# A change to a kernel

A Trainium2 kernel in raw Bass. Each change is traced through the code before it is run; then its result is given, and at the end why.

## The inputs

From the reference program:

~~~python
D_MODEL = 1024
BATCH = 1
SEQ = 256
DEPTH = 2
N_MIXERS = 2
N_POOL_LAYERS = (DEPTH + 1) // 2
N_MOBA_LAYERS = DEPTH // 2
POOL_WINDOWS = (2, 4, 8, 16)
N_POOL_GROUPS = len(POOL_WINDOWS)
POOL_GROUP = D_MODEL // N_POOL_GROUPS
HEAD_DIM = 64
N_HEADS = D_MODEL // HEAD_DIM
MOBA_BLOCK = 256
MOBA_TOPK = 3
Q_CHUNK = 128
NUM_BUCKETS = 32
MAX_DISTANCE = 1024
D_FF = 4 * D_MODEL
EPS = 1e-6
DEPTH_2 = 1
D_CONV = 1024
CONV_K = 31
D_RNN = 1280
LRU_HEADS = 16
LRU_BLOCK = D_RNN // LRU_HEADS
LRU_CONV_K = 4
LRU_C = 8.0
D_FF_2 = ((int(math.ceil(8 * D_MODEL / 3)) + 255) // 256) * 256
IN_SPLITS = (2 * D_CONV, D_RNN, D_RNN, D_MODEL, D_MODEL)
D_IN = sum(IN_SPLITS)
_drawn_inputs = setup_inputs
def setup_inputs(seed=0):
    out = dict(first_inputs(seed))
    for name, value in second_inputs(seed + 1).items():
        if name != "x":
            out[name + "_2"] = value
    return out
def setup_inputs(seed=0):
    import zlib
    import numpy as np
    out = dict(_drawn_inputs(seed))
    spreads = {}
    factors = {'norm_mix': 7.384,
     'norm_mlp': 3.835,
     'pool_scale': 3.608,
     'norm1_g_2': 4.959,
     'b_in_2': 3.388,
     'conv_dw_b_2': 12.495,
     'conv_ln_g_2': 142.965,
     'conv_ln_b_2': 132.477,
     'conv_b_out_2': 92.867,
     'lru_conv_b_2': 12.586,
     'lru_ba_2': 55.546,
     'lru_bx_2': 46.045,
     'norm2_g_2': 17.816,
     'norm_f_g_2': 23.239}
    for name, (base, spread) in spreads.items():
        noise = np.random.default_rng([zlib.crc32(name.encode()), seed]).standard_normal(out[name].shape)
        drawn = base * np.exp(spread * noise) if base else spread * noise
        out[name] = __import__('jax').numpy.asarray(drawn.astype(out[name].dtype))
    for name, factor in factors.items():
        out[name] = (out[name] * factor).astype(out[name].dtype)
    return out
~~~

## The kernel

This version passes the check below. Parts that the changes do not touch are left out, as marked.

~~~python
from contextlib import ExitStack, contextmanager
import math
import numpy as np
import concourse.bass as bass
from concourse import mybir
ALU = mybir.AluOpType
ACT = mybir.ActivationFunctionType
AX = mybir.AxisListType
F32 = mybir.dt.float32
F32R = mybir.dt.float32r
P = 128
SEQ = 256
D = 1024
DC = D // P
# ... lines 15 to 20 left out
TAPS, RTAPS = 31, 4
UT = 8
PAIR = 2 * UT * P
RAW = 4
HL = 4
LINE, HALF = 128, 16
ROW = 288
HI_LEAD = 4
LO_LEAD = 3
PHASES = [("pool", 2, 8), ("up0", 32, 32), ("down0", 32, 8), ("qkv", 24, 24), ("o", 8, 8),
# ... lines 31 to 33 left out
GLU_SPLIT = 8
WHOLE = ("rg", "gb", "ga", "lru")
ACT_READS = ("rg", "gates", "gb", "ga")
U0, B0, T0, A0, NATIVE = {}, {}, {}, {}, set()
# ... lines 38 to 40 left out
        U0[name], B0[name], T0[name], A0[name] = units, tiles, by_vector, by_scalar
# ... lines 42 to 52 left out
N_PAIRS = N_UNITS // 2
# ... lines 54 to 59 left out
SC1, SH1, G1, SC2, SH2, G2 = range(6)
MOD_ORDER = (1, 0, 2, 4, 3, 5)
MODS = 48
MOD_FIRST = 20
MOD_POOL = 16
# ... lines 65 to 71 left out
VEC = {}
def _columns():
    at = 0
# ... lines 75 to 78 left out
        VEC[name] = at
        at += k
    return at
NVEC = _columns()
# ... lines 83 to 101 left out
TAPS_AT["gb"][-1] = LAST_TAPS
GATE_AT = [(n * GATE_UNITS // len(GATES),
# ... lines 104 to 113 stand in the diff
        def sb(name, shape, dt=F32, where=ctx):
            return where.enter_context(nc.sbuf_tensor(name, shape, dt))
        def sem(name):
            return ctx.enter_context(nc.semaphore(name))
        def half_line(name, where=ctx):
            where.enter_context(nc.sbuf_tensor(f"{name}_half_line", [P, HALF], F32, align_bytes=LINE))
        raw = sb("raw", [P, RAW, PAIR])
# ... lines 121 to 130 left out
        vec = sb("vec", [P, NVEC])
        modv = sb("modv", [P, 96])
        gain = sb("gain", [P, 4, DC])
        gate0 = sb("gate0", [P, DC])
# ... lines 135 to 140 stand in the diff
        newt = sb("newt", [P, 2, SEQ])
        acc = sb("acc", [P, SEQ])
        acc2 = sb("acc2", [P, SEQ])
        sq = sb("sq", [P, 2, SEQ])
# ... lines 145 to 151 stand in the diff
        sb2 = sb("sb2", [P, 2, SEQ], F32, first)
        with ExitStack() as part:
# ... lines 154 to 209 left out
        banks = [ctx.enter_context(nc.psum_tensor(f"bank{b}", [P, 512], F32)) for b in range(8)]
        row_banks, col_banks, stat_bank = (banks[4], banks[6]), (banks[5], banks[7]), banks[6]
        s_bank, t_bank, o_bank = banks[6], banks[7], banks[3]
        landed = [sem(f"landed{k}") for k in range(RAW)]
        hi_done = sem("hi_done")
        lo_done = sem("lo_done")
        pe_units = sem("pe_units")
# ... lines 217 to 222 stand in the diff
        x_in_s, vec_in, small_in, inv_in = sem("x_in_s"), sem("vec_in"), sem("small_in"), sem("inv_in")
        consts = sem("consts")
# ... lines 225 to 230 left out
        var_done = sem("var_done")
# ... lines 232 to 283 left out
        def col(name, k, n=1):
            return vec[:, VEC[name] + k:VEC[name] + k + n]
        def loop_units(eng, name, step, end=None):
            n = PHASES[[p[0] for p in PHASES].index(name)][1] if end is None else end
            full = n // 8
            if full > 1:
                with eng.Fori(0, full) as i:
                    for j in range(8):
                        step(i, j)
                tail = range(8 * full, n)
            else:
                tail = range(n)
            for v in tail:
                step(v // 8, v % 8)
# ... lines 298 to 307 left out
        def freed(name, v):
            v -= 4
            if v < 0:
                at = [p[0] for p in PHASES].index(name) - 1
# ... lines 312 to 318 left out
        def one(i, k=1):
            return bass.ds(i, k) if not isinstance(i, int) else slice(i, i + k)
        def chunk(t, i, w=SEQ):
            return t[:, one(i), 0:w].rearrange("p a n -> p (a n)")
        def reverse(t):
            step, count = t.ap[0]
            return bass.AP(t.tensor, t.offset + P - 1, [[step, count], [P, 2], [-1, P]])
        block = ctx.enter_context(nc.Block())
        @block.sync
        def _(sp):
# ... lines 329 to 336 stand in the diff
                    sp.wait_ge(lo_done, 2 * (p - RAW) + 2 - base)
                elif p >= RAW and 2 * (p - RAW) in NATIVE:
                    sp.wait_ge(pe_units, 2 * (p - RAW) + 2)
                elif p >= RAW:
                    sp.wait_ge(lo_done, splits(2 * (p - RAW) + 1))
                sp.dma_start(raw[:, s, :], weights[one(p)].rearrange("a p n -> p (a n)")).then_inc(landed[s], 16)
            for q in range(4):
                piece(q, q)
            sp.dma_start(rbx[0:32, :], rel_bias).then_inc(small_in, 16)
            sp.dma_start(bkt[:], buckets).then_inc(small_in, 16)
# ... lines 347 to 367 stand in the diff
                for seg, base in ((slice(0, 128), 128), (slice(128, 384), 0)):
                    src = bass.AP(scratch.tensor, base + 2 * 384 * a,
                                  [[1, P], [384, 2], [1, seg.stop - seg.start]])
                    sp.dma_start(toep[:, a % 2, :, seg], src).then_inc(toep_in[a % 2], 16)
# ... lines 372 to 390 stand in the diff
                    pair(4 * i + p0 + s, (p0 + s) % RAW)
            p1 = p0 + RAW * loops
            p0 = N_PAIRS - (N_PAIRS - (max(NATIVE) + 1) // 2 - RAW) // RAW * RAW
            for p in range(p1, p0):
                pair(p, p % RAW)
            with sp.Fori(0, (N_PAIRS - p0) // RAW) as i:
                for s in range(RAW):
# ... lines 398 to 403 left out
        def _(pool):
# ... lines 405 to 412 left out
            pool.wait_ge(pe_units, U0["glu"])
# ... lines 414 to 416 left out
        def _(pe):
            def product(dst, slot, s, r_hi, r_lo, start, stop):
                hi = w_hi[:, slot, s * P:(s + 1) * P]
                lo = w_lo[:, slot, s * P:(s + 1) * P]
                pe.matmul(dst, hi, r_hi, start=start, stop=False, skip_group_check=True)
                pe.matmul(dst, hi, r_lo, start=False, stop=False, skip_group_check=True)
                return pe.matmul(dst, lo, r_hi, start=False, stop=stop, skip_group_check=True)
# ... lines 424 to 458 stand in the diff
            pe.wait_ge(consts, 8)
# ... lines 460 to 472 stand in the diff
                for mi in range(4):
# ... lines 474 to 477 left out
                    for kk in range(2):
                        k = 2 * (m // 2) + kk
                        mm = product(out_bank("pool", m)[:, 0:SEQ], v % HL, 2 * mi + kk, pool_hi[:, k, :], pool_lo[:, k, :],
# ... lines 481 to 490 stand in the diff
                    pe.wait_ge(tile_read, T0[name] + 8 * i + j - 2)
# ... lines 492 to 495 left out
                dst = out_bank(name, 8 * i + j if name == "qkv" else j)
                for k in range(DC):
                    if j == 0 and ready is not None:
# ... lines 499 to 511 stand in the diff
                dst = out_bank(name, j // 4)
                if j % 4 == 0:
                    pe.wait_ge(tile_read, 2 * i + (T0[name] + j // 4 - 1))
                for s in range(UT):
                    k = 8 * (j % 4) + s
                    if j < 4:
                        pe.wait_ge(hid_lo_done, base + k + 1)
# ... lines 519 to 543 stand in the diff
                pe.wait_ge(qkv_done, 3 * a + 2)
                if 2 * a + e:
                    pe.wait_ge(logit_done, 2 * a + e)
                else:
                    pe.wait_ge(var_done, 3)
# ... lines 549 to 558 left out
            def turn(a, e):
# ... lines 560 to 564 left out
                for b in range(3):
                    mm = pe.transpose(t_bank[:, b * P:(b + 1) * P], probn[:, e, b * P:(b + 1) * P], ident[:])
                mm.then_inc(pt_done, 1)
            def weigh(a):
# ... lines 569 to 571 left out
                for e in range(2):
                    dst = o_bank[64 * e:64 * e + 64, :]
                    pe.matmul(dst[:, 0:256], vtok[:, a % 2, 64 * e:64 * e + 64], pT[:, e, 0:256], start=True, stop=False,
                              skip_group_check=True)
                    mm = pe.matmul(dst[:, 128:256], vtok[:, a % 2, 128 + 64 * e:192 + 64 * e], pT[:, e, 256:384],
                                   start=False, stop=True, skip_group_check=True)
                mm.then_inc(pv_done, 1)
            def o_part(j, chunks):
                unit_ready("o", 0, j)
                pe.wait_ge(tile_read, T0["o"] + max(0, j - 3))
                for k in chunks:
                    pe.wait_ge(o_lo_done, k + 1)
                    mm = product(out_bank("o", j)[:, 0:SEQ], (U0["o"] + j) % HL, k, o_hi[:, k, :], o_lo[:, k, :], k == 0, k == DC - 1)
                    if k == DC - 1:
                        mm.then_inc(pe_units, 1)
            pe.wait_ge(tile_read, T0["qkv"])
            pe.wait_ge(shift_done, 2)
            for j in range(DC + 2):
                a = j - 1
                for part in range(3):
                    v = 3 * j + part
                    if j < DC:
                        whole("qkv", v // 8, v % 8, xg_hi, xg_lo, SEQ + 2, (xg_lo_done, 8))
                    if v == 0:
                        stats((acc_done, 17), acc)
                    if part == 0:
                        if 0 <= a < DC:
# ... lines 599 to 606 stand in the diff
                            o_part(0, (6,))
                            o_part(1, (6,))
                            o_part(2, range(0, 7))
                    if part == 1:
                        if 0 <= a < DC:
                            scores(a, 1)
                        if 1 <= a <= DC:
# ... lines 614 to 631 stand in the diff
                at = U0[name] + v
                slot = (at // 2) % RAW
                pe.wait_ge(landed[slot], 16 * (at // 8 + 1))
                pe.wait_ge(*freed(name, v))
                for k in range(DC):
                    mm = pe.matmul(out_bank(name, v)[:, 0:SEQ], raw[:, slot, ((at % 2) * UT + k) * P:((at % 2) * UT + k + 1) * P],
                                   src[:, k, 0:SEQ], start=k == 0, stop=k == DC - 1)
                mm.then_inc(pe_units, 1)
# ... lines 640 to 717 left out
            for v in range(11, 22):
                unit_ready("w2", 0, v)
                for s in range(UT):
                    m, k = LAST_TILES[UT * (v - 11) + s]
                    mm = product(banks[m][:, 0:SEQ], (U0["w2"] + v) % HL, s, f_hi[:, k, :], f_lo[:, k, :], k == 0, k == F2C - 1)
                mm.then_inc(pe_units, 1)
            stats((acc_done, 53), acc, dst=banks[0])
        @block.scalar
        def _(act):
            def split(name, i, j):
                at = U0[name] + j + HI_LEAD
                if isinstance(i, int) and (8 * i + at >= N_UNITS or 8 * i + at in NATIVE):
                    return
                slot = (at // 2) % RAW
                act.wait_ge(landed[slot], 16 * i + 16 * (at // 8 + 1))
                if not isinstance(i, int) or 8 * i + at >= HL:
# ... lines 734 to 748 stand in the diff
            act.wait_ge(x_in_s, 16)
# ... lines 750 to 776 stand in the diff
                if gains is not None:
                    act.activation(chunk(xg_hi, m), chunk(x, m), ACT.Copy, scale=gains(m)).then_inc(xg_hi_done, 1)
# ... lines 779 to 783 left out
            def col_at(name, m):
                return vec[:, bass.ds(m + VEC[name], 1)] if not isinstance(m, int) else col(name, m)
            def gain_at(n):
                return lambda m: gain[:, n, one(m)]
            act.wait_ge(gain_done, 2)
            for m in range(DC):
                act.wait_ge(tile_read, m + 1)
                if m >= 2:
# ... lines 792 to 800 stand in the diff
                act.wait_ge(tile_read, 8 * i + (T0[name] + j + 1))
                base = 0 if name == "up0" else 32
# ... lines 803 to 829 stand in the diff
                act.activation(prob[:, e, 128:384], logit[:, e, 128:384], ACT.Exp, bias=smx[:, e, 3:4],
                               accum_out=smx[:, e, 5:6]).then_inc(exp_done, 1)
            def copy_pt(a, e):
# ... lines 833 to 835 left out
                act.activation(pT[:, e, :], t_bank[:, 0:384], ACT.Copy).then_inc(pt_copied, 1)
            for j in range(DC + 2):
                a = j - 1
                for part in range(3):
                    v = 3 * j + part
                    if j < DC:
                        if v == 0:
                            root(3)
                        act.wait_ge(tile_read, T0["qkv"] + v + 1)
# ... lines 845 to 849 left out
                        act.activation(reverse(qT[:, j % 2, :]) if part == 0 else (kT, vT)[part - 1][:, j % 2, :],
# ... lines 851 to 864 stand in the diff
                        if 1 <= a <= DC:
                            act.wait_ge(pv_done, a)
                            act.activation(o_hi[:, a - 1, :].rearrange("p (b n) -> p b n", b=2), reverse(o_bank[:, 0:SEQ]), ACT.Copy).then_inc(o_hi_done, 1)
                        if 0 <= a < DC:
                            copy_pt(a, 0)
                    if j < DC:
# ... lines 871 to 878 stand in the diff
            loop_units(act, "down1", lambda i, j: down("down1", i, j, 3, lambda m: gain1[:, one(m)]))
            def activate(name, n, k, dst, func, b):
                act.wait_ge(tile_read, T0[name] + n + 1)
                act.activation(dst, ab[:, n % 2, 0:SEQ], func, bias=col("b_in", b)).then_inc(z_done, 1)
            def activate_psum(name, n, dst, func, b):
                act.wait_ge(pe_units, U0[name] + n + 1)
                act.activation(dst, out_bank(name, n)[:, 0:SEQ], func, bias=col("b_in", b)).then_inc(act_read, 1)
            def xb_high(m):
                act.wait_ge(xb_done, m + 1)
                act.activation(act_hi[:, m, :], rx[:, m, RTAPS - 1:], ACT.Copy).then_inc(act_hi_done, 1)
# ... lines 889 to 1007 left out
        def _(ve):
# ... lines 1009 to 1013 left out
            def split(name, i, j):
                at = U0[name] + j + LO_LEAD
# ... lines 1016 to 1028 left out
            def variance(n, nv, src):
                ve.wait_ge(stat_mm, n)
                ve.tensor_scalar(var[:], src[:, 0:SEQ], 1.0 / D, EPS, ALU.mult, ALU.add).then_inc(var_done, 1)
            def norm(n, nv, dst, src=stat_bank):
                variance(n, nv, src)
                rsqrt(nv, dst)
# ... lines 1035 to 1050 stand in the diff
                src = modv[:, at:at + DC].rearrange("p (c a) -> p c a", a=1).broadcast_to((P, DC, 2))
                link(ve.tensor_copy(xg_hi[:, :, SEQ:SEQ + 2], src))
                ve.tensor_tensor(xg_lo[:, :, SEQ:SEQ + 2], src, xg_hi[:, :, SEQ:SEQ + 2].bitcast(F32), ALU.subtract).then_inc(shift_done, 1)
            ve.wait_ge(x_sq, 1)
            ve.tensor_reduce(acc[:], over_chunks(h_pad[:, :, 16:]), AX.X, ALU.add).then_inc(stat_in, 1)
# ... lines 1056 to 1066 left out
            link(ve.tensor_scalar(sp[:, 4, :], col("lam", 0, RC), -1.0, 0.0, ALU.mult, ALU.max))
            link(ve.tensor_tensor(sp[:, 5, :], sp[:, 5, :], sp[:, 4, :], ALU.add))
            link(ve.tensor_scalar(sp[:, 6, :], sp[:, 5, :], -8.0, None, ALU.mult))
            link(ve.tensor_scalar(sp[:, 7, :], sp[:, 5, :], 8.0, None, ALU.mult))
            link(ve.tensor_tensor(gain1[:], col("norm_final", 0, DC), col("norm1", 0, DC), ALU.mult))
# ... lines 1072 to 1077 stand in the diff
            make_gain(0, 8 * SC1, col("norm_mix", 0, DC))
            mod_group(1)
# ... lines 1080 to 1124 left out
            def up(name, i, j):
                base = 0 if name == "up0" else 32
                ve.wait_ge(pe_units, 8 * i + (U0[name] + j + 1))
                ve.tensor_tensor(ab[:, j % 2, :], out_bank(name, j)[:, 0:SEQ + 2], rstd[:], ALU.mult).then_inc(tile_read, 1)
                split(name, i, j)
                t = 8 * i + j
                ve.wait_ge(sq2_done, 8 * i + (base + j + 1))
                ve.tensor_copy(chunk(hid_hi, t), sb2[:, j % 2, :]).then_inc(hid_hi_done, 1)
# ... lines 1133 to 1147 stand in the diff
                    ve.memset(acc2[:], 0.0).then_inc(acc2_done, 1)
            def residual(name, i, j, gate):
                m = 2 * i + j
                dst, src = chunk(x, m), out_bank(name, j)[:, 0:SEQ]
                if gate is None:
                    ve.tensor_tensor(dst, src, dst, ALU.add).then_inc(tile_read, 1)
                else:
                    g = modv[:, gate + m:gate + m + 1] if isinstance(m, int) else modv[:, bass.ds(m + gate, 1)]
                    ve.scalar_tensor_tensor(dst, src, g, dst, ALU.mult, ALU.add).then_inc(tile_read, 1)
            def finish(name, n, i, j, gains):
                m = 2 * i + j
                if gains is not None:
                    ve.wait_ge(xg_hi_done, 2 * i + (8 * n + j + 1))
                    src = xg_hi[:, one(m), 0:SEQ].rearrange("p a n -> p (a n)")
                    dst = xg_lo[:, one(m), 0:SEQ].rearrange("p a n -> p (a n)")
# ... lines 1163 to 1166 left out
                if name == "down1":
                    ve.wait_ge(acc2_done, 2 * i + (j + 1))
                    ve.tensor_tensor(acc2[:], acc2[:], sq[:, 1, :], ALU.add).then_inc(acc2_done, 1)
                ve.tensor_tensor(acc[:], acc[:], sq[:, 0 if name == "down1" else j % 2, :], ALU.add).then_inc(acc_done, 1)
            def down(name, n, i, j, gate, gains):
                if j % 4 < 3:
                    split(name, i, j)
                else:
                    ve.wait_ge(pe_units, 8 * i + (U0[name] + j + 1))
                    residual(name, i, j // 4, gate)
# ... lines 1177 to 1195 stand in the diff
                ve.wait_ge(score_done, h + 1)
                ve.scalar_tensor_tensor(logit[:, e, :], s_bank[:, 0:384], float(HD) ** -0.5, toep[:, a % 2, e, :],
                                        ALU.mult, ALU.add).then_inc(logit_done, 1)
                ve.wait_ge(logit_done, h + 1)
                ve.tensor_reduce(smx[:, e, 0:1], logit[:, e, 0:128], AX.X, ALU.max)
                ve.tensor_reduce(smx[:, e, 1:2], logit[:, e, 128:384], AX.X, ALU.max).then_inc(max_done, 1)
# ... lines 1202 to 1208 left out
            for j in range(DC + 2):
                a = j - 1
                for part in range(3):
# ... lines 1212 to 1215 left out
                    if j < DC:
                        if v == 0:
                            norm(3, 3, rstd[:, 0:SEQ])
                        ve.wait_ge(pe_units, U0["qkv"] + v + 1)
                        if v >= 2:
                            ve.wait_ge(qkv_done, v - 1)
                        ve.tensor_tensor(ab[:, v % 2, :], out_bank("qkv", v)[:, 0:SEQ + 2], rstd[:], ALU.mult).then_inc(tile_read, 1)
                        split("qkv", v // 8, v % 8)
                    if part == 0 and 0 <= a < DC:
                        logits(a, 0)
                    if part == 1:
# ... lines 1227 to 1234 stand in the diff
                        if 1 <= a <= DC:
# ... lines 1236 to 1242 stand in the diff
            clear(2)
            for j in range(8):
                ve.wait_ge(pe_units, U0["o"] + j + 1)
                residual("o", 0, j, 48 + 8 * G1)
# ... lines 1247 to 1257 stand in the diff
                ve.wait_ge(pe_units, U0[name] + v + 1)
                ve.tensor_tensor(ab[:, v % 2, 0:SEQ], out_bank(name, v)[:, 0:SEQ], rstd[:, 0:SEQ], ALU.mult).then_inc(tile_read, 1)
# ... lines 1260 to 1266 left out
            def low(n, m, src, ready):
                ve.wait_ge(*ready)
# ... lines 1269 to 1272 left out
            def taps(n0, n1):
                for n in range(n0, min(n1, LAST_TAPS)):
                    pair, k, m = n // (2 * (TAPS - 1)), n % (2 * (TAPS - 1)) // 2 + 1, n % 2
# ... lines 1276 to 1513 left out
    b_mod = inputs["b_mod"].reshape(2, 6, D)[:, list(MOD_ORDER)]
# ... lines 1515 to 1545 left out
~~~

## The check

Each version is built for the chip and then run in the instruction-level simulator with its race detector on. The run must end, and the outputs must be finite and agree with the reference within bounds. A version can fail by a data race, a semaphore race, a deadlock, NaN or inf, wrong values, a read of memory that it has not written, or a refusal by the build. The simulator fills memory that was never written with NaN and refuses most reads of bytes that still belong to an earlier tile.

## Change 1, to the kernel above

~~~diff
--- before.py
+++ after.py
@@ -104,10 +104,13 @@
             n - sum(t * GATE_UNITS // len(GATES) < n * GATE_UNITS // len(GATES) for t in range(len(GATES))))
            for n in range(len(GATES))]
 GATE_DONE = [GATE_AT[n][0] for n, g in enumerate(GATES) if g[4]]
-def mod_slot(q):
-    return q % 4 if q < MOD_FIRST else q % 2
-def mod_landed(q):
-    return 16 * sum(mod_slot(r) == mod_slot(q) for r in range(q + 1))
+ROWS = 4
+GROUPS = MODS // ROWS
+MOD_AT = {("up0", 8): 5, ("up0", 24): 6, ("down0", 8): 7, ("down0", 24): 8, ("qkv", 6): 9, ("qkv", 18): 10, ("up1", 8): 11}
+COLS_AT = {("up0", 10): 5, ("up0", 26): 6, ("down0", 10): 7, ("down0", 26): 8, ("qkv", 10): 9, ("qkv", 22): 10, ("up1", 10): 11}
+PIECES_AFTER = {5: 2, 6: 11, 7: 19, 8: 27, 9: 35, 10: 42, 11: 48}
+def pieces_after(p):
+    return [ROWS * g + p - first for g, first in PIECES_AFTER.items() if 0 <= p - first < ROWS]
 def build(nc, weights, w_mod, x_in, vectors, rel_bias, buckets, inv_count, identity, out):
     scratch = nc.dram_tensor("bias_by_distance", [HEADS, 384], F32, kind="Internal").ap()
     with ExitStack() as ctx:
@@ -135,6 +138,7 @@
         gain1 = sb("gain1", [P, DC])
         ones = sb("ones", [P, P])
         ident = sb("ident", [P, P])
+        pick = sb("pick", [P, ROWS])
         rstd = sb("rstd", [P, SEQ + 2])
         rstd1 = sb("rstd1", [P, SEQ])
         var = sb("var", [P, SEQ])
@@ -145,7 +149,7 @@
         ab = sb("ab", [P, 2, SEQ + 2])
         sp = sb("sp", [P, 8, RC])
         first = ExitStack()
-        cz = sb("cz", [P, DC, 32], F32, first)
+        cz = sb("cz", [P, DC, 64], F32, first)
         mod_raw = sb("mod_raw", [P, 4, DC * SEQ], F32, first)
         mod_row = sb("mod_row", [P, 2, SEQ], F32, first)
         ub = sb("ub", [P, 2, SEQ], F32, first)
@@ -217,6 +221,7 @@
         tile_read = sem("tile_read")
         mod_in = [sem(f"mod_in{k}") for k in range(4)]
         mod_rows = sem("mod_rows")
+        pick_done = sem("pick_done")
         mod_copied = sem("mod_copied")
         mod_cols = sem("mod_cols")
         mod_read = sem("mod_read")
@@ -329,8 +334,8 @@
             sp.dma_start(x[:], x_in).then_inc(x_in_s, 16)
             sp.dma_start(vec[:], vectors).then_inc(vec_in, 16)
             def piece(q, s):
-                if not isinstance(q, int) or q >= 4:
-                    sp.wait_ge(mod_rows, q - (3 if isinstance(q, int) and q < MOD_FIRST else 1))
+                if q >= 4:
+                    sp.wait_ge(mod_rows, q - 3)
                 sp.dma_start(mod_raw[:, s, :], w_mod[one(q)].rearrange("a p n -> p (a n)")).then_inc(mod_in[s], 16)
             def pair(p, s, base=0):
                 if not isinstance(p, int):
@@ -347,21 +352,19 @@
             sp.dma_start(ident[:], identity).then_inc(small_in, 16)
             sp.dma_start(invc[:], bass.AP(inv_count.tensor, 0, [[0, P], [SEQ, 4], [1, SEQ]])).then_inc(inv_in, 16)
             for q in range(4, 12):
-                piece(q, mod_slot(q))
+                piece(q, q % 4)
                 if q == 7:
                     pair(0, 0)
             sp.wait_ge(bias_cp, 1)
             sp.dma_start(scratch, bydist[:]).then_inc(bias_out, 16)
             for q in range(12, MOD_FIRST):
-                piece(q, mod_slot(q))
-            def mlp_loads(i):
-                for s in range(4):
-                    pair(4 * i + 1 + s, (1 + s) % RAW)
-                    if s >= 2:
-                        piece(2 * i + MOD_FIRST + s - 2, s - 2)
-            mlp_loads(0)
-            with sp.Fori(1, 8) as i:
-                mlp_loads(i)
+                piece(q, q % 4)
+            def pair_and_pieces(p):
+                pair(p, p % RAW)
+                for q in pieces_after(p):
+                    piece(q, q % 4)
+            for p in range(1, U0["qkv"] // 2):
+                pair_and_pieces(p)
             def toeplitz(a):
                 if a >= 2:
                     sp.wait_ge(logit_done, 2 * (a - 2) + 2)
@@ -372,19 +375,15 @@
             sp.wait_ge(bias_out, 16)
             p0 = U0["qkv"] // 2
             for n in range(12):
-                pair(p0 + n, (p0 + n) % RAW)
+                pair_and_pieces(p0 + n)
                 if n == 3:
                     sp.wait_ge(pe_units, U0["qkv"])
                 for a in range(DC):
                     if n == max(3, min(11, (3 * a + 1) // 2 + 1)):
                         toeplitz(a)
-                for q in range(DC):
-                    if n == max(1, (3 * q - 2) // 2 + 1):
-                        piece(36 + q, q % 2)
-            for a in range(4):
-                pair(p0 + 12 + a, (p0 + 12 + a) % RAW)
-                piece(44 + a, a % 2)
-            p0 += 16
+            for a in range(8):
+                pair_and_pieces(p0 + 12 + a)
+            p0 += 20
             loops = (U0["glu"] // 2 - p0) // RAW
             with sp.Fori(0, loops) as i:
                 for s in range(RAW):
@@ -424,35 +423,35 @@
             def unit_ready(name, i, j):
                 pe.wait_ge(hi_done, count_of(name, i, j))
                 pe.wait_ge(lo_done, count_of(name, i, j))
-            def rows(q, s, ready):
-                pe.wait_ge(mod_in[s], ready)
-                if isinstance(q, int) and q < MOD_FIRST:
-                    if q == 1:
-                        pe.wait_ge(var_done, 1)
-                    if q >= 2:
-                        pe.wait_ge(mod_copied, q - 1)
-                else:
-                    pe.wait_ge(mod_copied, q)
-                row_bank = row_banks[q % 2 if isinstance(q, int) and q < MOD_FIRST else 0]
+            def rows(q):
+                g, r = q // ROWS, q % ROWS
+                pe.wait_ge(mod_in[q % 4], 16 * (q // 4 + 1))
+                if r == 0 and g == 1:
+                    pe.wait_ge(var_done, 1)
+                if r == 0 and g >= 2:
+                    pe.wait_ge(mod_copied, g - 1 if q < MOD_FIRST else g)
+                row_bank = row_banks[g % 2 if q < MOD_FIRST else 0]
                 for k in range(DC):
-                    g = k % 4
-                    mm = pe.matmul(row_bank[32 * g:32 * g + 32, 0:SEQ], cz[:, k, :], mod_raw[:, s, SEQ * k:SEQ * (k + 1)],
-                                   start=k < 4, stop=k >= 4, tile_position=(0, 32 * g))
+                    c = k % 4
+                    mm = pe.matmul(row_bank[32 * c:32 * c + 32, 0:SEQ], cz[:, k, 31 - r:63 - r],
+                                   mod_raw[:, q % 4, SEQ * k:SEQ * (k + 1)], start=r == 0 and k < 4, stop=r == ROWS - 1 and k >= 4,
+                                   tile_position=(0, 32 * c), skip_group_check=True)
                 mm.then_inc(mod_rows, 1)
-            def cols(q, s):
-                pe.wait_ge(mod_copied, q + 1)
-                if isinstance(q, int) and q < MOD_FIRST:
-                    g = q // 4
-                    dst, at = col_banks[g % 2], 2 * (q % 4)
-                    if g >= 2:
-                        pe.wait_ge(mod_read, g - 1)
-                else:
-                    dst, at = col_banks[0], 0
-                    pe.wait_ge(mod_read, q - (MOD_FIRST - 5))
+            def cols(g):
+                pe.wait_ge(mod_copied, g + 1)
+                if g >= 2:
+                    pe.wait_ge(mod_read, g - 1 if g < MOD_FIRST // ROWS else g)
+                dst = col_banks[g % 2 if g < MOD_FIRST // ROWS else 0]
                 for half in range(2):
-                    mm = pe.matmul(dst[:, at + half:at + half + 1], mod_row[:, s, half * P:(half + 1) * P],
-                                   ones[:, 0:1], start=True, stop=True)
+                    mm = pe.matmul(dst[:, ROWS * half:ROWS * half + ROWS], mod_row[:, g % 2, half * P:(half + 1) * P],
+                                   pick[:], start=True, stop=True)
                 mm.then_inc(mod_cols, 1)
+            def mod_work(name, v):
+                if (name, v) in MOD_AT:
+                    for r in range(ROWS):
+                        rows(ROWS * MOD_AT[name, v] + r)
+                if (name, v) in COLS_AT:
+                    cols(COLS_AT[name, v])
             def stats(ready, src, at=0, dst=stat_bank):
                 pe.wait_ge(*ready)
                 pe.matmul(dst[:, at:at + SEQ], ones[:], src[:], start=True, stop=True).then_inc(stat_mm, 1)
@@ -460,13 +459,14 @@
             pe.wait_ge(c_act, 1)
             stats((stat_in, 1), acc)
             for q in range(MOD_POOL):
-                rows(q, q % 4, mod_landed(q))
+                rows(q)
                 if q == 3:
                     pe.wait_ge(small_in, 48)
                     pe.matmul(banks[0][0:HEADS, 0:384], rbx[:], bkt[:], start=True, stop=True).then_inc(bias_mm, 1)
-                if q:
-                    cols(q - 1, (q - 1) % 2)
-            cols(MOD_POOL - 1, (MOD_POOL - 1) % 2)
+                    pe.wait_ge(pick_done, 1)
+                if q % ROWS == 0 and q:
+                    cols(q // ROWS - 1)
+            cols(MOD_POOL // ROWS - 1)
             pe.wait_ge(bias_cp, 1)
             for v in range(2):
                 unit_ready("pool", 0, v)
@@ -481,10 +481,8 @@
                                      kk == 0, kk == 1)
                 mm.then_inc(pe_units, 1)
             for q in range(MOD_POOL, MOD_FIRST):
-                rows(q, q % 4, mod_landed(q))
-                if q > MOD_POOL:
-                    cols(q - 1, (q - 1) % 2)
-            cols(MOD_FIRST - 1, (MOD_FIRST - 1) % 2)
+                rows(q)
+            cols(MOD_FIRST // ROWS - 1)
             def whole(name, i, j, r_hi, r_lo, n, ready=None):
                 unit_ready(name, i, j)
                 if name == "qkv":
@@ -499,13 +497,6 @@
                         pe.wait_ge(ready[0], ready[1] + k + 1)
                     mm = product(dst[:, 0:n], (U0[name] + j) % HL, k, r_hi[:, k, 0:n], r_lo[:, k, 0:n], k == 0, k == DC - 1)
                 mm.then_inc(pe_units, 1)
-            def with_piece(i, j, base):
-                if j % 4 == 2:
-                    rows(2 * i + (MOD_FIRST + base + j // 4), j // 4, 16 * i + (landed_base(j // 4) + 16 + 16 * (base // 2)))
-                if j % 4 == 3:
-                    cols(2 * i + (MOD_FIRST + base + j // 4), j // 4)
-            def landed_base(s):
-                return 16 * sum(mod_slot(q) == s for q in range(MOD_FIRST))
             def down(name, i, j):
                 unit_ready(name, i, j)
                 base = 0 if name == "down0" else 32
@@ -519,25 +510,31 @@
                     mm = product(dst[:, 0:SEQ], (U0[name] + j) % HL, s, hid_hi[:, k, :], hid_lo[:, k, :], k == 0, k == FFC - 1)
                 mm.then_inc(pe_units, 1)
                 if name == "down0":
-                    with_piece(i, j, 8)
+                    mod_work(name, 8 * i + j)
             def first_down(name):
                 pe.wait_ge(tile_read, T0[name])
-                loop_units(pe, name, lambda i, j: down(name, i, j))
+                if name == "down0":
+                    for v in range(32):
+                        down(name, v // 8, v % 8)
+                else:
+                    loop_units(pe, name, lambda i, j: down(name, i, j))
             def up_phase(name):
                 pe.wait_ge(tile_read, T0[name])
                 sums = (acc_done, 8 if name == "up0" else 26)
                 pe.wait_ge(shift_done, 1 if name == "up0" else 3)
                 def step(i, j):
                     whole(name, i, j, xg_hi, xg_lo, SEQ + 2, (xg_lo_done, 0 if name == "up0" else 16))
-                    if name == "up0":
-                        with_piece(i, j, 0)
-                for j in range(8):
-                    step(0, j)
-                    if j == 0:
+                    if isinstance(i, int):
+                        mod_work(name, 8 * i + j)
+                unrolled = 32 if name == "up0" else 16
+                for v in range(unrolled):
+                    step(v // 8, v % 8)
+                    if v == 0:
                         stats(sums, acc)
-                with pe.Fori(1, 4) as i:
-                    for j in range(8):
-                        step(i, j)
+                if name == "up1":
+                    with pe.Fori(2, 4) as i:
+                        for j in range(8):
+                            step(i, j)
             up_phase("up0")
             first_down("down0")
             def scores(a, e):
@@ -599,8 +596,8 @@
                             scores(a, 0)
                         if 1 <= a <= DC:
                             turn(a - 1, 1)
-                        if j <= DC:
-                            rows(36 + j, j % 2, mod_landed(36 + j))
+                        if j < DC:
+                            mod_work("qkv", v)
                         if j == DC:
                             o_part(0, range(0, 6))
                         if j == DC + 1:
@@ -614,18 +611,14 @@
                             weigh(a - 1)
                         if 0 <= a < DC:
                             values(a)
-                        if j <= DC:
-                            cols(36 + j, j % 2)
+                        if j < DC:
+                            mod_work("qkv", v)
                         if j == DC:
                             o_part(1, range(0, 6))
                     if part == 2 and 0 <= a < DC:
                         turn(a, 0)
             for j in range(8):
                 o_part(j, (7,) if j < 3 else range(DC))
-                if j % 2 == 0 and j < 6:
-                    rows(45 + j // 2, (j // 2 + 1) % 2, mod_landed(45 + j // 2))
-                if j % 2 == 1 and j < 6:
-                    cols(45 + j // 2, (j // 2 + 1) % 2)
             up_phase("up1")
             first_down("down1")
             def native(name, v, src):
@@ -734,15 +727,15 @@
                     act.wait_ge(pe_units, 8 * i + at - HL + 1)
                 act.activation(w_hi[:, at % HL, :], raw[:, slot, (at % 2) * UT * P:(at % 2 + 1) * UT * P],
                                ACT.Copy).then_inc(hi_done, 1)
-            def mod_copy(q, s):
-                act.wait_ge(mod_rows, q + 1)
-                if not isinstance(q, int) or q >= 2:
-                    act.wait_ge(mod_cols, q - 1)
-                row_bank = row_banks[q % 2 if isinstance(q, int) and q < MOD_FIRST else 0]
-                act.activation(mod_row[:, s, :], row_bank[:, 0:SEQ], ACT.Copy).then_inc(mod_copied, 1)
-            def mod_piece(i, j, base):
-                if j % 4 == 2:
-                    mod_copy(2 * i + (MOD_FIRST + base + j // 4), j // 4)
+            def mod_copy(g):
+                act.wait_ge(mod_rows, ROWS * g + ROWS)
+                if g >= 2:
+                    act.wait_ge(mod_cols, g - 1)
+                row_bank = row_banks[g % 2 if g < MOD_FIRST // ROWS else 0]
+                act.activation(mod_row[:, g % 2, :], row_bank[:, 0:SEQ], ACT.Copy).then_inc(mod_copied, 1)
+            def mod_work(name, v):
+                if (name, v) in MOD_AT:
+                    mod_copy(MOD_AT[name, v])
             def root(n):
                 act.wait_ge(var_done, n)
                 act.activation(newt[:, 0, :], var[:], ACT.Sqrt).then_inc(root_done, 1)
@@ -750,27 +743,24 @@
             act.activation(h_pad[:, :, 16:], x[:], ACT.Square).then_inc(x_sq, 1)
             act.wait_ge(vec_in, 16)
             act.wait_ge(consts, 1)
-            act.activation(cz[:, :, 0:1], vec[:, VEC["c"]:VEC["c"] + DC].rearrange("p (c a) -> p c a", a=1),
+            act.activation(cz[:, :, 31:32], vec[:, VEC["c"]:VEC["c"] + DC].rearrange("p (c a) -> p c a", a=1),
                            ACT.Silu).then_inc(c_act, 1)
             act.activation(sp[:, 0, :], col("lam", 0, RC), ACT.Abs).then_inc(c_act, 1)
             act.wait_ge(c_act, 2)
             act.activation(sp[:, 1, :], sp[:, 0, :], ACT.Exp, scale=-1.0).then_inc(c_act, 1)
             root(1)
-            for q in range(8):
-                mod_copy(q, q % 2)
+            for g in range(2):
+                mod_copy(g)
             act.wait_ge(xr_done, 1)
             act.wait_ge(gain_done, 1)
             act.wait_ge(mod_read, 2)
             for m in range(DC):
                 act.activation(h_pad[:, m, 16:], h_pad[:, m, 16:], ACT.Identity, bias=modv[:, 8 * SH1 + m:8 * SH1 + m + 1],
                                scale=gain[:, 0, m:m + 1]).then_inc(h_done, 1)
-                if m == 5:
-                    mod_copy(8, 0)
-            mod_copy(9, 1)
+            mod_copy(2)
             for v in (-4, -3):
                 split("pool", 0, v)
-            for q in range(10, MOD_POOL):
-                mod_copy(q, q % 2)
+            mod_copy(3)
             def res_square(name, n, i, j, gains, m_end=None):
                 m = 2 * i + j
                 act.wait_ge(tile_read, 2 * i + (T0[name] + j + 1))
@@ -792,9 +782,8 @@
                     act.wait_ge(acc_done, m - 1)
                 act.activation(xg_hi[:, m, 0:SEQ], x[:, m, :], ACT.Copy, scale=gain[:, 1, m:m + 1]).then_inc(xg_hi_done, 1)
                 act.activation(sq[:, m % 2, :], x[:, m, :], ACT.Square).then_inc(sq_done, 1)
-                if m in (3, 4, 6, 7):
-                    q = MOD_POOL + (3, 4, 6, 7).index(m)
-                    mod_copy(q, q % 2)
+                if m == 6:
+                    mod_copy(4)
             for v in (-2, -1, 0, 1):
                 split("pool", 0, v)
             def up(name, i, j):
@@ -803,27 +792,30 @@
                 act.activation(ub[:, j % 2, :], ab[:, j % 2, 0:SEQ], ACT.Relu, bias=ab[:, j % 2, SEQ:SEQ + 1]).then_inc(relu_done, 1)
                 act.wait_ge(relu_done, 8 * i + (base + j + 1))
                 act.activation(sb2[:, j % 2, :], ub[:, j % 2, :], ACT.Square).then_inc(sq2_done, 1)
-                if name == "up0":
-                    mod_piece(i, j, 0)
+                if isinstance(i, int):
+                    mod_work(name, 8 * i + j)
                 split(name, i, j)
             def up_phase(name, n):
-                for j in range(8):
-                    if j == 0:
+                unrolled = 32 if name == "up0" else 16
+                for v in range(unrolled):
+                    if v == 0:
                         root(n)
-                    up(name, 0, j)
-                act.preload_act_table(ACT.Relu)
-                with act.Fori(1, 4) as i:
-                    for j in range(8):
-                        up(name, i, j)
+                    up(name, v // 8, v % 8)
+                if name == "up1":
+                    act.preload_act_table(ACT.Relu)
+                    with act.Fori(2, 4) as i:
+                        for j in range(8):
+                            up(name, i, j)
             def down(name, i, j, n, gains):
                 if j % 4 == 3:
                     res_square(name, n, i, j // 4, gains)
                 if name == "down0":
-                    mod_piece(i, j, 8)
+                    mod_work(name, 8 * i + j)
                 split(name, i, j)
             up_phase("up0", 2)
             act.wait_ge(gain_done, 3)
-            loop_units(act, "down0", lambda i, j: down("down0", i, j, 1, gain_at(2)))
+            for v in range(32):
+                down("down0", v // 8, v % 8, 1, gain_at(2))
             def exps(a, e):
                 act.wait_ge(neg_done, 2 * a + e + 1)
                 act.activation(prob[:, e, 0:128], logit[:, e, 0:128], ACT.Exp, bias=smx[:, e, 2:3], accum_out=smx[:, e, 4:5])
@@ -851,14 +843,12 @@
                                        ab[:, v % 2, 0:SEQ].rearrange("p (b n) -> p b n", b=2) if part == 0 else ab[:, v % 2, 0:SEQ], ACT.Identity,
                                        bias=ab[:, v % 2, SEQ:SEQ + 1]).then_inc(qkv_done, 1)
                     if part == 0:
-                        if j < DC:
-                            mod_copy(36 + j, j % 2)
                         if 1 <= a <= DC:
                             copy_pt(a - 1, 1)
-                        if j == DC:
-                            mod_copy(36 + j, j % 2)
                         if 0 <= a < DC:
                             exps(a, 0)
+                        if j < DC:
+                            mod_work("qkv", v)
                     if part == 1 and 0 <= a < DC:
                         exps(a, 1)
                     if part == 2:
@@ -871,8 +861,6 @@
                         split("qkv", v // 8, v % 8)
             act.wait_ge(gain_done, 4)
             for j in range(8):
-                if j % 2 == 0 and j < 6:
-                    mod_copy(45 + j // 2, (j // 2 + 1) % 2)
                 res_square("o", 2, 0, j, gain_at(3))
                 split("o", 0, j)
             up_phase("up1", 4)
@@ -1035,16 +1023,14 @@
             def over_chunks(t):
                 return t.rearrange("p c t -> p t c")
             def mod_group(g):
-                ve.wait_ge(mod_cols, 4 * g + 4)
-                ve.tensor_tensor(modv[:, 8 * g:8 * g + 8], col_banks[g % 2][:, 0:8], col("b_mod", 8 * g, 8), ALU.add).then_inc(mod_read, 1)
+                ve.wait_ge(mod_cols, g + 1)
+                src = col_banks[g % 2 if g < MOD_FIRST // ROWS else 0][:, 0:8].rearrange("p (h r) -> p r h", h=2)
+                dst, b_mod = (t.rearrange("p (r h) -> p r h", h=2) for t in (modv[:, 8 * g:8 * g + 8], col("b_mod", 8 * g, 8)))
+                ve.tensor_tensor(dst, src, b_mod, ALU.add).then_inc(mod_read, 1)
                 ve.wait_ge(mod_read, g + 1)
-            def mod_two(q, wait=True):
-                ve.wait_ge(mod_cols, q + 1)
-                c = 2 * q
-                ve.tensor_tensor(modv[:, bass.ds(c, 2)], col_banks[0][:, 0:2], vec[:, bass.ds(c + VEC["b_mod"], 2)], ALU.add).then_inc(mod_read, 1)
-            def mod_two_at(i, j, base):
-                if j % 4 == 3:
-                    mod_two(2 * i + (MOD_FIRST + base + j // 4))
+            def mod_work(name, v):
+                if (name, v) in COLS_AT:
+                    mod_group(COLS_AT[name, v])
             def make_gain(n, sc, norm_col):
                 ve.scalar_tensor_tensor(gain[:, n, :], modv[:, sc:sc + DC], 1.0, norm_col, ALU.add, ALU.mult).then_inc(gain_done, 1)
             def shift(at):
@@ -1072,6 +1058,8 @@
             norm(1, 1, rstd[:, 0:SEQ])
             ve.tensor_tensor(h_pad[:, :, 16:], x[:], rstd[:, 0:SEQ].rearrange("p (a n) -> p a n", a=1).broadcast_to((P, DC, SEQ)),
                              ALU.mult).then_inc(xr_done, 1)
+            ve.wait_ge(small_in, 48)
+            ve.tensor_reduce(pick[:], ident[:].rearrange("p (c r) -> p r c", c=4)[:, 0:ROWS, :], AX.X, ALU.add).then_inc(pick_done, 1)
             ve.wait_ge(bias_mm, 1)
             ve.tensor_copy(bydist[:], banks[0][0:HEADS, 0:384]).then_inc(bias_cp, 1)
             mod_group(0)
@@ -1133,15 +1121,17 @@
                 ve.wait_ge(hid_hi_done, 8 * i + (base + j + 1))
                 ve.tensor_tensor(chunk(hid_lo, t), sb2[:, j % 2, :], chunk(hid_hi, t).bitcast(F32),
                                  ALU.subtract).then_inc(hid_lo_done, 1)
-                if name == "up0":
-                    mod_two_at(i, j, 0)
+                if isinstance(i, int):
+                    mod_work(name, t)
             def up_phase(name, n):
                 norm(n, n, rstd[:, 0:SEQ])
-                for j in range(8):
-                    up(name, 0, j)
-                with ve.Fori(1, 4) as i:
-                    for j in range(8):
-                        up(name, i, j)
+                unrolled = 32 if name == "up0" else 16
+                for v in range(unrolled):
+                    up(name, v // 8, v % 8)
+                if name == "up1":
+                    with ve.Fori(2, 4) as i:
+                        for j in range(8):
+                            up(name, i, j)
             def clear(n, two=False):
                 ve.memset(acc[:], 0.0).then_inc(acc_done, 1)
                 if two:
@@ -1177,19 +1167,15 @@
                     split(name, i, j)
                     finish(name, n, i, j // 4, gains)
                 if name == "down0":
-                    mod_two_at(i, j, 8)
+                    mod_work(name, 8 * i + j)
             up_phase("up0", 2)
-            ve.wait_ge(mod_read, 13)
             make_gain(2, 48 + 8 * SC1, col("norm_mix", 8, DC))
             ve.wait_ge(gain_done, 3)
             clear(1)
-            with ve.Fori(0, 3) as i:
-                for j in range(8):
-                    down("down0", 1, i, j, 8 * G2, lambda m: gain[:, 2, one(m)])
-            ve.wait_ge(mod_read, 17)
-            shift(48 + 8 * SH1)
-            for j in range(8):
-                down("down0", 1, 3, j, 8 * G2, lambda m: gain[:, 2, one(m)])
+            for v in range(32):
+                if v == 24:
+                    shift(48 + 8 * SH1)
+                down("down0", 1, v // 8, v % 8, 8 * G2, lambda m: gain[:, 2, one(m)])
             def logits(a, e):
                 h = 2 * a + e
                 ve.wait_ge(toep_in[a % 2], 32 * (a // 2 + 1))
@@ -1227,8 +1213,8 @@
                         if 0 <= a < DC:
                             normalize(a, 0)
                             logits(a, 1)
-                        if j <= DC:
-                            mod_two(36 + j)
+                        if j < DC:
+                            mod_work("qkv", v)
                     if part == 2:
                         if 0 <= a < DC:
                             normalize(a, 1)
@@ -1236,7 +1222,6 @@
                             ve.wait_ge(o_hi_done, a)
                             two = [t[:, a - 1, :].rearrange("p (b n) -> p b n", b=2) for t in (o_lo, o_hi)]
                             ve.tensor_tensor(two[0], reverse(o_bank[:, 0:SEQ]), two[1].bitcast(F32), ALU.subtract).then_inc(o_lo_done, 1)
-            ve.wait_ge(mod_read, 29)
             make_gain(3, 48 + 8 * SC2, col("norm_mlp", 8, DC))
             ve.wait_ge(gain_done, 4)
             shift(48 + 8 * SH2)
@@ -1247,11 +1232,8 @@
                 split("o", 0, j)
                 if j:
                     finish("o", 2, 0, j - 1, lambda m: gain[:, 3, one(m)])
-                if j % 2 == 1 and j < 6:
-                    mod_two(45 + j // 2)
             finish("o", 2, 0, 7, lambda m: gain[:, 3, one(m)])
             up_phase("up1", 4)
-            ve.wait_ge(mod_read, 33)
             clear(3, two=True)
             loop_units(ve, "down1", lambda i, j: down("down1", 3, i, j, 48 + 8 * G2, lambda m: gain1[:, one(m)]))
             def scaled(name, v, w=SEQ):
~~~

### Trace

1. Hunks in diff order.
 - Constants: `ROWS = 4`, `GROUPS`, `MOD_AT`, `COLS_AT` and `PIECES_AFTER` replace `mod_slot` and `mod_landed`.
 - Buffers: new `pick` [P,4]; `cz` grows from 32 to 64 columns. New semaphore `pick_done`.
 - SP: `piece` uses slot q % 4 and waits for `mod_rows` q-3. `pair_and_pieces` replaces `mlp_loads` and the qkv piece placement, and p0 advances by 20.
 - PE: `rows` accumulates four pieces into one row bank (4 or 6). `cols` multiplies by `pick` into bank 5 or 7. `mod_work` is called in up0, down0, qkv and up1. up0 and down0 are unrolled.
 - ACT: `mod_copy(g)` once per group. Silu goes to `cz` column 31.
 - DVE: `pick` is reduced from `ident`. `mod_group` covers every group. The old `mod_read` waits 13, 17, 29 and 33 are removed.

2. Is the product right? `cz[:, k, 31 - r:63 - r]` is 32 wide and holds c at index r. Piece r therefore lands on partition 32c + r, with c = k % 4, and adds zero to the other rows. That needs zeros in the rest of `cz`; the clearing of `cz` is in left-out lines. r=0 reads 31..62 and r=3 reads 28..59, inside 64. `start=r == 0 and k < 4` fires once per quadrant. The Trainium skill's PSUM page states that `first_mm` clears a bank only on the quadrants written, so the four starts do not disturb one another. The later 28 matmuls of the group add.

3. Is `pick` right and written in time? `ident` viewed as c=4, r=32, cut to r 0..3 and summed over c, gives 1 where p % 32 == r. DVE waits for `small_in` 48, the total of three DMAs. PE waits for `pick_done` 1 before `cols(0)`. DVE reaches `pick` after `norm(1, ...)`, which needs only the first `stats` and ACT's `root(1)`, so there is no cycle. The product sums the four quadrants into column 4*half + r. `mod_group` maps 4h + r to 2r + h, so piece 4g + r, half h, goes to `modv` 8g + 2r + h = 2q + h. That index agrees with the old `mod_two`. One PSUM input is legal for DVE.

4. Bank and row-buffer reuse.
 - `rows` for g=2 waits for `mod_copied` 1, and for g=3 it waits for 2; these are the last users of banks 4 and 6.
 - g=1 waits for `var_done` 1 because bank 6 held the statistics.
 - g≥5 waits for `mod_copied` g, since only bank 4 is used.
 - `mod_copy(g)` waits for `mod_cols` g-1 before it overwrites `mod_row[:, g % 2]`.
 - `cols(2)` waits for `mod_read` 1, and `cols(5)` waits for 5.
 These close. `out_bank` is left out, so group 11 in up1 is not checked against it.

5. Prologue order. rows(0..3), the bias matmul, rows(4), `cols(0)`. ACT runs `root(1)`, then `mod_copy(0)` on `mod_rows` 4. `cols(1)` at q=8 releases `mod_read` 2, on which ACT waits before the h loop. `mod_copy(2)` follows, then pool splits -4 and -3 on pair 0, which SP issues at q == 7, then `mod_copy(3)`. `cols(3)` needs `mod_copied` 4 and then pool begins. Rows 16..19 wait for `mod_copied` 3. No cycle appears.

6. Groups against their users. Group 5 gives modv 40..47, the gate of down0, read at up0 10. Group 6 gives 48.. for `make_gain(2)`. Group 7 is read at down0 10, before `shift` at v=24. Group 8 feeds "o", 9 feeds `make_gain(3)`, 10 feeds `shift(48 + 8 * SH2)`, and 11 feeds down1. Each `mod_group` ends with `ve.wait_ge(mod_read, g + 1)`, which replaces the removed waits.

7. SP's supply in up0 and down0. The old loops loaded pairs 1..32 before qkv, so U0["qkv"] = 66 and p0 = 33. Pieces 20..23 follow pairs 2..5. PE needs them after up0 v=8, unit 10. Pair 5 needs `lo_done` only through unit 3, so this passes. Pieces 24..27 follow pairs 11..14. Pair 14 needs low parts through unit 21, and PE needs the pieces at unit 26. Pieces 28..31 follow pairs 19..22, with unit 37 needed against unit 42. Pieces 32..35 follow pairs 27..30, with unit 53 against unit 58. None of these stalls.

8. Supply in qkv, group 9. Pieces 36..39 follow pairs 35..38, n = 2..5. SP also issues `toeplitz(a)` in iteration `max(3, min(11, (3 * a + 1) // 2 + 1))`: a=0,1 at n=3; 2 at 4; 3 at 6; 4 at 7; 5 at 9; 6 at 10; 7 at min(11, 12) = 11. Before piece 39, SP passes `toeplitz(2)`, which waits for `logit_done` 2. That is `logits(0,1)`, in DVE's part 1 at j=1, v=4. PE wants the pieces at v=6, later, so group 9 proceeds.

9. Group 10: can SP deliver piece 43 before PE needs it? `PIECES_AFTER[10]` is 42, so pieces 40, 41, 42 and 43 follow pairs 42, 43, 44 and 45. Pair 44 is n=11. Pair 45 is the first trip of `for a in range(8): pair_and_pieces(p0 + 12 + a)`, after the whole n loop. Between pieces 42 and 43 the n=11 trip runs `toeplitz(7)`, which begins `sp.wait_ge(logit_done, 2 * (a - 2) + 2)`, that is 12.

10. Who raises `logit_done` to 12? `logits(a, e)` increments once, and its own `ve.wait_ge(logit_done, h + 1)` with h = 2a + e fixes the numbering: 12 is `logits(5, 1)`. DVE runs it at j=6, part 1, after waiting for unit v=19 and for `score_done` 12. The score is PE's `scores(5, 1)`, at j=6, part 1, v=19.

11. What does PE do before v=19? At v=18, j=6, part 0, a=5, it issues the unit, `scores(5, 0)`, `turn(4, 1)`, then `mod_work("qkv", 18)`. That calls rows(40..43). rows(43) has `pe.wait_ge(mod_in[q % 4], 16 * (q // 4 + 1))`, slot 3 at 176. Slot 3 receives q = 3, 7, ..., 43, eleven transfers, so 176 needs piece 43 itself. With ten landed the value is 160.

12. Does anything break the cycle? PE waits for piece 43. SP sits at `logit_done` >= 12 with at most 11 reached, from `logits(5, 0)`. DVE waits for PE's unit v=19 and `scores(5, 1)`, which stand behind rows(43). All three queues are in program order and no other printed instruction loads piece 43. ACT stops in `mod_copy(10)`, whose `mod_rows` 44 is one short. In the removed code, piece 43 came at n = (3*7 - 2)//2 + 1 = 10, ahead of `toeplitz(7)`, and was consumed at j=7.

13. Remaining places. Group 11's pieces follow pairs 48..51 and come after the stall. p0 = 53 changes only where SP's later loop begins. `cz` and `pick` add little space, and the total cannot be formed from the printed lines.

14. Weighing. The arithmetic, bank reuse and earlier supply close on the printed waits. The PE–SP–DVE cycle at qkv v=18 does not depend on timing: piece 43 is queued behind `toeplitz(7)`, which needs scores that PE issues only after consuming piece 43. The forecast is a deadlock. The main doubts are left-out lines: the clearing of `cz`, and `out_bank`.

Verdict before the run: it deadlocks (chance of passing: 4 in 100).

### Result

The version deadlocked.

~~~text
DeadlockException: Deadlock detected!
simulate(): machine quiescent with 39 timeline(s) still parked — deadlock:
  core 0 I-10517: parked on SemWait { wait: SyncWait { sync_type: semaphore, id: 106, ant_name: Some("pe_units"), wait_mode: sem_ge_imm, wait_value: Some(86), wait_reg: None }, receive_overhead_ns: 11 }
  core 0 I-250: parked on SemWait { wait: SyncWait { sync_type: semaphore, id: 152, ant_name: Some("logit_done"), wait_mode: sem_ge_imm, wait_value: Some(12), wait_reg: None }, receive_overhead_ns: 0 }
  core 0 I-3576: parked on SemWait { wait: SyncWait { sync_type: semaphore, id: 111, ant_name: Some("mod_in3"), wait_mode: sem_ge_imm, wait_value: Some(176), wait_reg: None }, receive_overhead_ns: 29 }
[cut]
~~~

## Trying a fix

Steps 9 to 12 of the trace found this fault: `mod_in3` waits for 176 (`rows(43)`), `logit_done` for 12 (`toeplitz(7)`), and `pe_units` for 86 (unit v=19). The list is cut. Piece 43 must precede `toeplitz(7)`; starting group 10 at pair 41 supplies that.

~~~diff
--- before.py
+++ after.py
@@ -109,5 +109,5 @@
 MOD_AT = {("up0", 8): 5, ("up0", 24): 6, ("down0", 8): 7, ("down0", 24): 8, ("qkv", 6): 9, ("qkv", 18): 10, ("up1", 8): 11}
 COLS_AT = {("up0", 10): 5, ("up0", 26): 6, ("down0", 10): 7, ("down0", 26): 8, ("qkv", 10): 9, ("qkv", 22): 10, ("up1", 10): 11}
-PIECES_AFTER = {5: 2, 6: 11, 7: 19, 8: 27, 9: 35, 10: 42, 11: 48}
+PIECES_AFTER = {5: 2, 6: 11, 7: 19, 8: 27, 9: 35, 10: 41, 11: 48}
 def pieces_after(p):
     return [ROWS * g + p - first for g, first in PIECES_AFTER.items() if 0 <= p - first < ROWS]
~~~

Piece 43 now follows pair 44, at the head of trip n=11. Only `toeplitz(6)` precedes it, needing `logit_done` 10 from `logits(4, 1)` at v=16. Its slot waits for `mod_rows` 40, reached at v=6. Each piece is still loaded once, so the counts stand. Group 11 needs pair 51 well before up1 v=8. The left-out bank choice and the reuse of the `first` buffers could hide a second fault, but success is more likely. Chance of passing: 83 in 100.

The patched version passed the check.

The run confirms that the new order ends with values in bounds; it was not run on a chip. The patch cures the cycle and gives up no part of the change. The forecast's "Only `toeplitz(6)` precedes it" is false: `toeplitz(0)` to `toeplitz(6)` do, and the last has the highest threshold. Its doubts about bank choice and `first` rested on left-out lines. Moving group 10's `MOD_AT` key to v = 21 is another place, untried.

## Why change 1 failed

The deciding rule comes from the code: each queue meets its waits in program order, and no other printed instruction loads piece 43. The kernel before change 1 issued piece 43 at n = 10, ahead of `toeplitz(7)`, and consumed it at j = 7, after `scores(5, 1)`. A chip would hang too; the Trainium skill's page on debugging hangs lists an unsatisfiable set of semaphore waits as a cause (not run).

The trace in hindsight. The trace's forecast was right, and steps 9 to 12 decided it. The clearing of `cz` and the `out_bank` rule for group 11 rested on left-out lines; the patched version changes one constant and passes, so in the simulator neither breaks the check.

To carry over. When loads are moved to other places in one issuing queue, take each load's consumer and check that no wait queued ahead of the load depends on work that the consumer's engine issues after it; check the last piece of each group at loop boundaries.
